# A change to a kernel

A Trainium2 kernel in raw Bass. Each change is traced through the code before it is run; then its result is given, and at the end why.

## The inputs

From the reference program:

~~~python
D_MODEL = 1024
BATCH = 1
SEQ = 512
DEPTH = 1
DEC_BATCH = 8
DEC_SEQ = 4
PAST_LEN = 2048
PAGE_SIZE = 128
HEAD_DIM = 64
HEADS_PER_GROUP = 8
DIL_GROUPS = ((128, 1), (512, 4), (2048, 16))
N_DIL = len(DIL_GROUPS)
N_ATTN_HEADS = N_DIL * HEADS_PER_GROUP
ATTN_WIDTH = N_ATTN_HEADS * HEAD_DIM
ATTN_OUT = HEADS_PER_GROUP * HEAD_DIM
ROT_DIM = HEAD_DIM // 4
ROPE_THETA = 500000.0
QUERY_BLOCK = 128
CONV_WIDTH = D_MODEL
CONV_K = 3
N_EXPERT_GROUPS = 4
EXPERTS_PER_GROUP = 4
TOP_K_IN_GROUP = 2
D_EXPERT = 512
RMS_EPS = 1e-6
IN_COLS = 3 * CONV_WIDTH + 3 * ATTN_WIDTH + 2 * D_MODEL
kernel_name = 'hybrid_conv_dilattn_hmoe_step'
~~~

The reference program's inputs, by name, type and shape:

~~~text
x_prompt: float32 [1, 512, 1024]
x_sample: float32 [8, 4, 1024]
cache_k1: float32 [1, 8, 128, 8, 64]
cache_v1: float32 [1, 8, 128, 8, 64]
cache_k2: float32 [1, 8, 512, 8, 64]
cache_v2: float32 [1, 8, 512, 8, 64]
cache_k3: float32 [1, 8, 2048, 8, 64]
cache_v3: float32 [1, 8, 2048, 8, 64]
state_conv: float32 [1, 8, 2, 1024]
c_prompt: float32 [1, 1024]
c_sample: float32 [8, 1024]
norm1_g: float32 [1, 1024]
norm2_g: float32 [1, 1024]
normf_g: float32 [1024]
w_ada: float32 [1, 1024, 6144]
b_ada: float32 [1, 6144]
w_in: float32 [1, 1024, 9728]
conv_w: float32 [1, 3, 1024]
w_conv_out: float32 [1, 1024, 1024]
w_attn_out: float32 [1, 512, 1024]
w_o: float32 [1, 1024, 1024]
w_rg: float32 [1, 1024, 4]
b_rg: float32 [1, 4]
w_re: float32 [1, 1024, 16]
b_re: float32 [1, 16]
w1: float32 [1, 4, 4, 1024, 512]
w3: float32 [1, 4, 4, 1024, 512]
w2: float32 [1, 4, 4, 512, 1024]
~~~

## The kernel

This version passes the check below. Parts that the changes do not touch are left out, as marked.

~~~python
from contextlib import ExitStack
import concourse.bass as bass
from concourse import mybir
F32 = mybir.dt.float32
F32R = mybir.dt.float32r
BF16 = mybir.dt.bfloat16
U16 = mybir.dt.uint16
I32 = mybir.dt.int32
ALU = mybir.AluOpType
ACT = mybir.ActivationFunctionType
AX = mybir.AxisListType
P = 128
D = 1024
KC = D // P
SEQ = 512
DEC_B, DEC_T = 8, 4
NS = DEC_B * DEC_T
NT = SEQ + NS
HALF = NT // 2
TILES = SEQ // P
# ... lines 21 to 23 left out
AC = HEADS * HD // P
WINDOWS = (128, 512, 2048)
# ... lines 26 to 32 left out
MAX_PAIRS = (MAX_TILES + 1) // 2
XTILES = 2 * MAX_PAIRS + 1
TABLE = 32
COUNT_STEPS = -(-NT // TS) - 1
COL_Q = 3 * D
COL_GC = COL_Q + 3 * GROUPS * AC * P
COL_GA = COL_GC + D
B_P = 9 * AC
A_P = 3 * KC
C_P = 4 * KC
D_P = KC
A0, C0 = B_P, B_P + A_P
D0 = C0 + C_P
N_P = D0 + D_P
RING = 4
LEAD = 3
BLOCK = 512
# ... lines 50 to 55 stand in the diff
UNITS = 2 * TILES
KEYS_P = SEQ + 2 * P
KEYS_S = 2 * SEQ + P + GROUPS * NS
ROT = 8
def _build(nc, x_prompt, x_sample, cache_k1, cache_v1, cache_k2, cache_v2, cache_k3, cache_v3,
           state_conv, c_prompt, c_sample, norm1_g, norm2_g, normf_g, w_ada, b_ada, w_in, conv_w,
           w_conv_out, w_attn_out, w_o, w_rg, b_rg, w_re, b_re, w1, w3, w2,
           k_ident, k_tri, k_sel, k_small, k_ropec, k_ropes, k_maskp, k_masks,
# ... lines 64 to 68 left out
    x_rows = nc.dram_tensor("x_rows", [XTILES * TS, D], F32, kind="Internal").ap()
# ... lines 70 to 72 left out
    class Region:
        def __init__(self, at):
            self.at = at
        def __call__(self, name, shape, dt=F32):
            n = 2 if dt in (BF16, U16) else 4
            for s in shape[1:]:
                n *= s
            t = nc.alloc_sbuf_tensor_at(name, shape, dt, offset=self.at)
            self.at += -(-n // 32) * 32
            assert self.at <= top, (name, self.at, top)
            return t
    keep = Region(base)
    ident = keep("ident", [P, P])
    small = keep("small", [P, 96])
    fold = keep("fold", [P, 32])
    cT = keep("cT", [P, KC, 32])
    stT = keep("stT", [P, KC, 2 * DEC_B])
    modT = keep("modT", [P, 5 * KC, 9])
    mrow = keep("mrow", [P, BLOCK])
    A1 = keep("A1", [P, KC, 9])
    A2 = keep("A2", [P, KC, 9])
    last2 = keep("last2", [P, KC, 2 + 2 * DEC_B])
    stat = keep("stat", [P, 8])
    rstd = keep("rstd", [P, 8])
    oT_at = keep.at
    oT = keep("oT", [P, AC, NT])
    yb_at = keep.at
    adar = Region(yb_at)("adar", [P, RING, 2, BLOCK])
    yb = keep("yb", [P, KC, NT])
    hHi = keep("hHi", [P, KC, NT], F32R)
    hraw = Region(keep.at)("hraw", [P, KC, NT])
    hLo = keep("hLo", [P, KC, NT], F32R)
    wraw = keep("wraw", [P, RING, KC, P])
    whi = keep("whi", [P, RING, KC, P], F32R)
    wlo = keep("wlo", [P, RING, KC, P], F32R)
    c_region = keep.at
# ... lines 109 to 122 stand in the diff
    maskp = r("maskp", [P, TILES, KEYS_P], U16)
    qT = r("qT", [P, 2, GROUPS, NT])
# ... lines 125 to 133 left out
    nb = r("nb", [P, 2])
    rs = r("rs", [P, 2])
    ri = r("ri", [P, 2])
    rope_at = r.at
# ... lines 138 to 140 left out
    r = Region(rope_at)
# ... lines 142 to 146 left out
    r = Region(keep.at)
    kvr = r("kvr", [P, RING, 4 * HEADS * HD])
    kTs_at = r.at
# ... lines 150 to 152 left out
    pTs_at = r.at
    pTs0 = r("pTs0", [P, 9, P])
    pTn0 = r("pTn0", [GROUPS * NS, P])
    masks = r("masks", [P, 2, KEYS_S], U16)
    sst = r("sst", [P, 2, 4])
    sample_end = r.at
    ltok = Region(pTs_at)("ltok", [2 + 2 * DEC_B, D])
    r = Region(kTs_at)
# ... lines 161 to 165 left out
    assert sample_end <= toks_at
    zrow = Region(top - 2048 - 64)("zrow", [P, 512])
    ybHi = Region(toks_at)("ybHi", [P, KC, NT], F32R)
    ybLo = Region(yb_at)("ybLo", [P, KC, NT], F32R)
    r = Region(c_region)
    mixLo = r("mixLo", [P, KC, NT], F32R)
    x2_at = r.at
# ... lines 173 to 178 left out
    r = Region(x2_at)
    x2 = r("x2", [P, TILES + 1, D])
    tokt = r("tokt", [P, 3, D])
    h2_at = r.at
# ... lines 183 to 197 left out
    sqj_at = r.at
    sqj = r("sqj", [P, TILES + 1, P], BF16)
    lgT = Region(sqj_at)("lgT", [20, 2, P])
    r = Region(h2_at)
    h2 = r("h2", [P, TILES + 1, D])
    lg_at = r.at
# ... lines 204 to 216 left out
    assert r.at <= toks_at
    r = Region(oT_at)
    e1 = r("e1", [P, 2, KC, DE])
    e3 = r("e3", [P, 2, KC, DE])
    e2_at = r.at
    e2 = r("e2", [P, 2, FC, D])
    h2T_at = r.at
    xg = r("xg", [TS, 2, D])
    xgT = r("xgT", [P, 2, KC, TS])
    sil = r("sil", [P, 2, FC, TS])
    hid_at = r.at
    hid = r("hid", [P, 2, FC, TS])
    hidLo = Region(hid_at)("hidLo", [P, 2, FC, TS], F32R)
    yev = r("yev", [TS, 2, D])
    assert r.at <= x2_at
    e2Lo = Region(e2_at)("e2Lo", [P, 2, FC, D], F32R)
    r = Region(h2_at)
    e2Hi = r("e2Hi", [P, FC, D], F32R)
    hidHi = r("hidHi", [P, FC, TS], F32R)
    assert r.at <= lg_at
    r = Region(h2T_at)
    h2T = r("h2T", [P, 2, KC, P])
    gate2 = r("gate2", [P, D])
    adar2 = r("adar2", [P, RING, 2, BLOCK])
    assert r.at <= x2_at
    r = Region(oT_at)
    ya = r("ya", [P, TILES + 1, D])
    yb2 = r("yb2", [P, TILES + 1, D])
    junk3 = r("junk3", [P, D])
    psum = nc.alloc_psum_tensor("psum", [P, 8, 512], F32)
# ... lines 247 to 253 left out
    wgc = win[:, :, COL_GC:COL_GC + D]
    wga = win[:, :, COL_GA:COL_GA + D]
    wo = w_o[0].rearrange("(k p) n -> p k n", p=P)
    w1_v = w1[0].rearrange("g e (k p) f -> (g e) p k f", p=P)
    w3_v = w3[0].rearrange("g e (k p) f -> (g e) p k f", p=P)
# ... lines 259 to 264 stand in the diff
        return wada[:, 2 * j:2 * j + 2, BLOCK * nb:BLOCK * nb + BLOCK]
    def piece_source(m):
        if m < A0:
            c, j = divmod(m, 9)
            g, kv = divmod(j, 3)
            col = COL_Q + GROUPS * AC * P * kv + AC * P * g + P * c
            return win[:, :, col:col + P]
        if m < C0:
            f, j = divmod(m - A0, 3)
            return win[:, :, D * j + P * f:D * j + P * f + P]
        assert m >= D0
        return wo[:, :, P * (m - D0):P * (m - D0) + P]
    def branch_source(j, cols):
        if j == 0:
            return wco[:, :, cols], wraw[:, 0]
        if j == 2:
            return wao[:, :, cols], wraw[:, 2, 0:AC]
        return (wgc if j == 1 else wga)[:, :, cols], wraw[:, j]
    kn_rows = nc.dram_tensor("kn_rows", [GROUPS, NS, AC * P], F32, kind="Internal").ap()
    vn_rows = nc.dram_tensor("vn_rows", [GROUPS, NS, AC * P], F32, kind="Internal").ap()
    SHIFTS = []
    for g in (2, 1):
# ... lines 287 to 289 left out
        for b in range(DEC_B):
            for kv in range(1 if g == 2 else 2):
                for i in range(parts):
                    src = caches[g][kv][0, b, DEC_T + i * n:DEC_T + (i + 1) * n].rearrange("r h d -> (r h d)")
                    dst = sample_kv[g][kv][0, b, i * n:(i + 1) * n].rearrange("r h d -> (r h d)")
                    SHIFTS.append((dst.rearrange("(x y) -> x y", x=64), src.rearrange("(x y) -> x y", x=64)))
    for kv in range(2):
        src = caches[0][kv][0, :, DEC_T:].rearrange("b r h d -> b (r h d)")
# ... lines 298 to 304 stand in the diff
    NEW_COL = 9 * P
    def cache_source(w):
        half, kv, j, g = kv_units[w]
# ... lines 308 to 326 left out
    with ExitStack() as ctx:
        def sem(name):
# ... lines 329 to 336 stand in the diff
        raw_in = [sem(f"raw_in{k}") for k in range(RING)]
        silu_done = sem("silu_done")
        first_T = sem("first_T")
        first_ev = sem("first_ev")
        ada_pe = sem("ada_pe")
# ... lines 342 to 348 left out
        xT_pe = sem("xT_pe")
# ... lines 350 to 355 left out
        lo_done = sem("lo_done")
# ... lines 357 to 381 left out
        o_ev = sem("o_ev")
        cu_done = sem("cu_done")
# ... lines 384 to 390 stand in the diff
        ktr_pe = sem("ktr_pe")
        ktr_act = sem("ktr_act")
# ... lines 393 to 414 left out
        late_in = sem("late_in")
# ... lines 416 to 437 left out
        xz_out = sem("xz_out")
# ... lines 439 to 450 left out
        ye_ev0 = sem("ye_ev0")
        ye_ev1 = sem("ye_ev1")
# ... lines 453 to 459 stand in the diff
        y_out = sem("y_out")
        kn_pe = sem("kn_pe")
# ... lines 462 to 474 left out
        def misc_use(G, part):
# ... lines 476 to 478 left out
            if part == 1:
                return G % 2 == 1 and m in ADA_AT
            return G % 2 == 0 and m - 1 in ADA_AT
        MISC = {(G, q): misc_before(G, q) for G in range(2 * C0) for q in range(3) if misc_use(G, q)}
        MISC_ALL = len(MISC)
        @block.sync
        def _(sp):
# ... lines 486 to 489 left out
            sp.dma_start(rows[48:56, :], norm1_g[0].rearrange("(c p) -> c p", p=P)).then_inc(cst_in, 16)
            sp.dma_start(rows[56:64, :], norm2_g[0].rearrange("(c p) -> c p", p=P)).then_inc(cst_in, 16)
# ... lines 492 to 527 stand in the diff
            for m in range(C0, C0 + RING):
                sp.wait_ge(lo_done, m - RING + 1)
                src, dst = branch_source(m - C0, slice(0, P))
                sp.dma_start(dst, src).then_inc(raw_in[m % RING], 16)
            sp.wait_ge(o_ev, UNITS * AC)
# ... lines 533 to 539 stand in the diff
                    done = 12 * h0 + 3 * j0 + (1, 2, 0).index(g0) + 1
                    if kv0 == 0:
# ... lines 542 to 544 left out
                src = cache_source(w)
                dst = kvr[:, w % RING, 0:kv_tiles(g) * 512]
                if g == 2:
                    dst = dst.rearrange("p (r n) -> p r n", n=512)
                sp.dma_start(dst, src).then_inc(kv_in[w % RING], 16)
            def shift_v3(b, j):
                n = (WINDOWS[2] - DEC_T) // 4
                src = cache_v3[0, b, DEC_T + j * n:DEC_T + (j + 1) * n].rearrange("b r h d -> (b r h d)")
                dst = v3_s[0, b, j * n:(j + 1) * n].rearrange("b r h d -> (b r h d)")
                sp.dma_start(dst.rearrange("(x y) -> x y", x=64), src.rearrange("(x y) -> x y", x=64))\
                    .then_inc(shift_out, 16)
            with sp.Fori(0, KC - 1) as f:
                for j in range(RING):
                    shift_v3(bass.ds(f, 1), j)
                    sp.wait_ge(lo_done, 4 * f + (C0 + j + 1))
                    src, dst = branch_source(j, bass.ds(f * P + P, P))
                    sp.dma_start(dst, src).then_inc(raw_in[j], 16)
            for m in range(D0, N_P):
                sp.wait_ge(lo_done, m - RING + 1)
                sp.dma_start(wraw[:, m % RING], piece_source(m)).then_inc(raw_in[m % RING], 16)
                if m == D0 + RING - 1:
                    sp.wait_ge(grp, 2 * D0)
                    sp.wait_ge(g_lo, 2 * KC)
                    for a in range(TILES):
                        for b in range(4):
                            sp.dma_start(x2[32 * b:32 * b + 32, a, :], xp_v[a, b]).then_inc(xr_in, 16)
                    sp.dma_start(x2[0:NS, TILES, :], xs_v).then_inc(xr_in, 16)
            sp.dma_start(tri[:, :], k_tri).then_inc(late_in, 16)
            sp.dma_start(cst[:, :], k_small).then_inc(late_in, 16)
            sp.dma_start(sel[:, :], k_sel).then_inc(late_in, 16)
            sp.dma_start(wr[:, :, 0:4], w_rg[0].rearrange("(k p) n -> p k n", p=P)).then_inc(late_in, 16)
            sp.dma_start(wr[:, :, 4:20], w_re[0].rearrange("(k p) n -> p k n", p=P)).then_inc(late_in, 16)
            sp.dma_start(br[:, 0:4], b_rg.to_broadcast([P, 4])).then_inc(late_in, 16)
            sp.dma_start(br[:, 4:20], b_re.to_broadcast([P, 16])).then_inc(late_in, 16)
# ... lines 579 to 584 left out
            sp.dma_start(gate2[0:NS, :], b_ada[0:1, 5 * D:6 * D].to_broadcast([NS, D])).then_inc(late_in, 16)
            for j in range(RING):
                sp.dma_start(adar2[:, j], ada_source(ADA_LAST[0], j)).then_inc(ada_in[0], 16)
# ... lines 588 to 590 left out
            sp.wait_ge(ada_pe, ADA_LAST[0] + 1)
            for j in range(RING):
                sp.dma_start(adar2[:, j], ada_source(ADA_LAST[1], j)).then_inc(ada_in[0], 16)
            sp.wait_ge(disp_out, 160)
# ... lines 595 to 601 stand in the diff
            sp.dma_start(xg[:, 0, :], x_rows[2 * TS:3 * TS, :]).then_inc(xg_in[0], 16)
            with sp.Fori(1, pairs) as jp:
# ... lines 604 to 622 left out
            sp.wait_ge(shift_out, 16 * (SHIFTS_AB + 4 * KC))
# ... lines 624 to 628 left out
        def _(pe):
# ... lines 630 to 638 left out
            def modulation(bank, ring):
                for kk in range(2):
                    for j in range(RING):
                        mm = pe.matmul(psum[NS * j:NS * j + NS, bank, :], cT[:, 2 * j + kk, :], ring[:, j, kk, :],
                                       start=(kk == 0), stop=(kk == 1))
                mm.then_inc(ada_pe, 1)
            def modulation_T(bank):
                for c in range(RING):
                    mm = pe.matmul(psum[:, bank, 16 * c:16 * c + 9], mrow[:, P * c:P * c + P], fold[:, 0:9],
# ... lines 648 to 664 stand in the diff
                if tt >= 2:
                    pe.wait_ge(xT_ev[0], tt - 1)
                    pe.wait_ge(xT_ev[1], tt - 1)
                for k in range(KC):
# ... lines 669 to 675 stand in the diff
            def project(m, slot, xhi, xlo, t, k_n=KC, free=None, fresh=False):
# ... lines 677 to 686 left out
            def keys_values_T(G):
# ... lines 688 to 691 left out
                if kind(m) == "k":
# ... lines 693 to 695 left out
                    src = kT[:, c % 2, g, :]
                else:
# ... lines 698 to 700 left out
                    src = vf[:, :]
                for a in range(TILES):
                    mm = pe.transpose(psum[:, BANK_KV, P * a:P * a + P], src[:, P * a:P * a + P], ident[:, :])
# ... lines 704 to 706 left out
                at = 0 if kind(m) == "k" else NS * g
                pe.matmul(psum[at:at + NS, BANK_MISC, 0:P], src[:, SEQ:NT], ident[:, :], start=True, stop=True)\
# ... lines 709 to 758 left out
            for G in range(2 * C0):
# ... lines 760 to 762 left out
                attend(G)
# ... lines 764 to 770 stand in the diff
                    modulation_T(BANK_MISC)
                if t == 0:
                    pe.wait_ge(lo_done, m + 1)
# ... lines 774 to 779 left out
            pe.wait_ge(bank_free[0], C0)
            pe.wait_ge(bank_free[1], C0)
# ... lines 782 to 853 left out
            with pe.Fori(0, KC) as f:
                for j in range(RING):
                    pe.wait_ge(lo_done, 4 * f + (C0 + j + 1))
# ... lines 857 to 859 left out
                    for t in range(2):
                        project(None, j, xhi, xlo, t, k_n=AC if j == 2 else KC, free=4 * f + (C0 + j))
# ... lines 862 to 869 left out
            for m in range(D0, N_P):
                pe.wait_ge(lo_done, m + 1)
# ... lines 872 to 876 left out
                if 1 <= f < 5:
# ... lines 878 to 880 left out
                    src, rows_n = (bcp, P) if f % 2 else (bcs, NS)
                    for k in range(KC):
                        mm = pe.transpose(psum[0:rows_n, 5 + k // 4, P * (k % 4):P * (k % 4) + P], src[:, k, :],
# ... lines 884 to 904 left out
            pe.wait_ge(late_in, 128)
# ... lines 906 to 918 left out
            router(TILES)
# ... lines 920 to 926 stand in the diff
            for tt in range(TILES + 1):
# ... lines 928 to 938 left out
            pe.wait_ge(mrow_done, len(ADA_FIRST) + 3)
# ... lines 940 to 958 left out
            with pe.Fori(0, pairs) as jp:
                for q in range(2):
# ... lines 961 to 974 left out
                    for n in range(2):
                        cols = slice(512 * n, 512 * n + 512)
                        pe.wait_ge(hi_done, 4 * jp + (N_P + 2 * q + n + 1))
                        pe.wait_ge(lo_done, 4 * jp + (N_P + 2 * q + n + 1))
# ... lines 979 to 984 left out
                                               start=(part == 0 and fc == 0), stop=(part == 2 and fc == FC - 1))
# ... lines 986 to 999 stand in the diff
                    act.wait_ge(sq_done, tt)
                act.activation(junk[0:n, :], xt[0:n, tt, :], ACT.Square,
                               accum_out=stat[0:n, tt:tt + 1]).then_inc(sq_done, 1)
# ... lines 1003 to 1011 stand in the diff
                    act.wait_ge(grp, pe_groups)
# ... lines 1013 to 1025 stand in the diff
                act.wait_ge(xT_ev[1], TILES + 1)
                for k in range(4 * half, 4 * half + 4):
                    act.activation(hHi[:, k, 0:SEQ], xT[:, k, 0:SEQ], ACT.Identity,
                                   bias=modT[:, k, 0:1], scale=A1[:, k, 0:1]).then_inc(hhi_done, 1)
                act.wait_ge(hsam_done, half + 1)
# ... lines 1031 to 1038 stand in the diff
                    if m + LEAD < C0:
                        split_hi_at(m + LEAD)
                    if 2 <= m < B_P + 2 and kind(m - 2) == "v":
# ... lines 1042 to 1047 left out
                        act.activation(Vt[:, c % 2, :, g, :], psum[:, BANK_KV, :].rearrange("p (a n) -> p a n", n=P),
                                       ACT.Copy).then_inc(vt_ev, 1)
                    step = step_of(G)
                    u = unit_at(step - 1)
                    if u:
# ... lines 1053 to 1055 left out
                        act.activation(pTa[:, :], psum[:, BANK_PT, 0:3 * P], ACT.Copy).then_inc(pta_ev, 1)
                    u = unit_at(step)
                    if u:
                        s = u[0] % 2
                        act.wait_ge(s_nb, u[0] + 1)
                        act.activation(pr[:, s], pr[:, s], ACT.Exp, bias=nb[:, s:s + 1], scale=SCALE,
                                       accum_out=rs[:, s:s + 1]).then_inc(s_exp, 1)
                if kind(m) == "b":
# ... lines 1064 to 1067 left out
                    act.activation(gb[:, t, :], psum[:, t, 0:HALF], ACT.Copy).then_inc(bank_free[t], 1)
                if kind(m) in "qkvu":
                    act.wait_ge(grp, G + 1)
                    if kind(m) in "qk":
# ... lines 1072 to 1074 left out
                        dst = rb[:, t, :]
                    elif kind(m) == "v":
                        if m >= 3:
                            act.wait_ge(kn_pe, 2 * (m // 3))
                        dst = vf[:, HALF * t:HALF * t + HALF]
                    else:
                        if m == A0:
                            act.wait_ge(rope_done, 4 * GROUPS * AC)
                        act.wait_ge(bank_free[t], m)
# ... lines 1084 to 1090 stand in the diff
                split_hi_at(m)
            act.wait_ge(yb_done, 2 * KC)
            for half in range(2):
                for n in range(0, 12 * AC, 2):
# ... lines 1095 to 1099 left out
                    act.activation(kTs[:, x % RING, 0:P * kv_tiles(g)], psum[:, 0, 0:P * kv_tiles(g)],
                                   ACT.Copy).then_inc(ktr_act, 1)
                    if half == 0 and n % 4 == 0 and n // 4 < KC:
                        act.activation(ybHi[:, n // 4, :], yb[:, n // 4, :], ACT.Copy).then_inc(yo_hi, 1)
# ... lines 1104 to 1108 left out
            act.activation(oHi[:, :, :], oT[:, :, :], ACT.Copy).then_inc(yo_hi, 1)
            with act.Fori(0, KC) as f:
                for j in range(RING):
                    split_hi(None, (j + LEAD) % RING, 16 * f + 16 * ((C0 + j + LEAD) // RING + 1), 8 * f + 2 * (C0 + j))
                    for t in range(2):
                        act.wait_ge(grp, 8 * f + (2 * (C0 + j) + t + 1))
# ... lines 1115 to 1118 left out
                        act.activation((gsg if j % 2 else gyc)[:, t, :], psum[:, t, 0:HALF],
                                       ACT.Sigmoid if j % 2 else ACT.Copy).then_inc(bank_free[t], 1)
            split_hi_at(D0 + LEAD)
            for f in range(KC):
                if D0 + LEAD + 1 + f < N_P:
                    split_hi_at(D0 + LEAD + 1 + f)
# ... lines 1125 to 1134 left out
            for tt in range(TILES + 1):
# ... lines 1136 to 1139 left out
                src = psum[:, 2 * (tt % 2):2 * (tt % 2) + 2, :].rearrange("p b (k n) -> p (b k) n", n=P)
                act.activation(h2T[:, tt % 2, :, 0:n], src[:, :, 0:n], ACT.Copy).then_inc(h2T_ev, 1)
# ... lines 1142 to 1150 left out
            with act.Fori(0, pairs) as jp:
                for q in range(2):
# ... lines 1153 to 1158 left out
                    for n in range(2):
                        cols = slice(512 * n, 512 * n + 512)
                        act.activation(e2Hi[:, :, cols], e2[:, q, :, cols], ACT.Copy).then_inc(hi_done, 1)
                    act.wait_ge(ye_pe, 4 * jp + (2 * q + 5))
                    act.wait_ge(ye_out[q], 16 * jp + 16)
                    act.activation(yev[:, q, 0:512], psum[0:TS, 6, :], ACT.Copy).then_inc(ye_ev0, 1)
# ... lines 1165 to 1167 left out
            def first_choice(tt):
                n = P if tt < TILES else NS
                act.wait_ge(yg_in[tt], 32)
                act.activation(ya[0:n, tt], ya[0:n, tt], ACT.Copy, scale=cw[0:n, 0, tt:tt + 1]).then_inc(ya_done, 1)
            first_choice(0)
            for tt in range(TILES + 2):
# ... lines 1174 to 1183 left out
                if tt:
# ... lines 1185 to 1187 left out
                    act.activation(x2[0:n, a, :], x2[0:n, a, :], ACT.Copy, scale=rstd[0:n, a:a + 1]).then_inc(xn_done, 1)
        @block.vector
        def _(dve):
# ... lines 1191 to 1207 left out
            def split_lo(slot, count):
                dve.wait_ge(hi_done, count)
                dve.tensor_tensor(wlo[:, slot], wraw[:, slot], whi[:, slot].bitcast(F32), ALU.subtract)\
                   .then_inc(lo_done, 1)
            def modulation_rows(i, bank):
                dve.wait_ge(ada_pe, i + 1)
# ... lines 1214 to 1216 left out
            def modulation_columns(i, blk, bank):
                dve.wait_ge(mT_pe, i + 1)
                return dve.tensor_tensor(modT[:, 4 * blk:4 * blk + 4, :],
                                         psum[:, bank, 0:64].rearrange("p (k n) -> p k n", n=16)[:, :, 0:9],
                                         small[:, 4 * blk:4 * blk + 4].unsqueeze(2).to_broadcast([P, 4, 9]), ALU.add)
            def first_modulation(i):
                modulation_rows(i, 4 + i % 2)
                modulation_columns(i, ADA_FIRST[i], 6 + i % 2).then_inc(ada_ev, 1)
            def modulate(half):
                ks = slice(4 * half, 4 * half + 4)
                dve.wait_ge(ada_ev, 2 * half + 2)
                own(dve.tensor_scalar(A1[:, ks, :], modT[:, KC + 4 * half:KC + 4 * half + 4, :], 1.0, None, ALU.add))
                dve.tensor_tensor(A1[:, ks, :], A1[:, ks, :],
                                  small[:, 48 + 4 * half:52 + 4 * half].unsqueeze(2).to_broadcast([P, 4, 9]),
                                  ALU.mult).then_inc(a1_done, 1)
                dve.wait_ge(a1_done, half + 1)
                dve.wait_ge(xT_ev[0], TILES + 1)
                dve.wait_ge(xT_ev[1], TILES + 1)
                src = xT[:, ks, SEQ:NT].rearrange("p k (b q) -> p k b q", q=DEC_T)
                dst = hraw[:, ks, SEQ:NT].rearrange("p k (b q) -> p k b q", q=DEC_T)
                shape = [P, 4, DEC_B, DEC_T]
                own(dve.tensor_tensor(dst, src, A1[:, ks, 1:9].unsqueeze(3).to_broadcast(shape), ALU.mult))
                dve.tensor_tensor(dst, dst, modT[:, ks, 1:9].unsqueeze(3).to_broadcast(shape), ALU.add)\
                   .then_inc(hsam_done, 1)
# ... lines 1241 to 1271 stand in the diff
                g, kv = divmod(j, 3)
                R = 4 * (m // 3) + 2 * kv + t
# ... lines 1274 to 1280 left out
            def conv(f, part):
                w = [small[:, 64 + KC * j + f:65 + KC * j + f] for j in range(3)]
                def tap(dst, src, j):
                    own(dve.scalar_tensor_tensor(dst, src, w[j], dst, ALU.mult, ALU.add))
# ... lines 1285 to 1311 left out
            for G in range(2 * C0):
# ... lines 1313 to 1332 left out
                if t == 0 and m + LEAD < C0:
                    split_lo((m + LEAD) % RING, m + LEAD + 1)
                if t == 0:
# ... lines 1336 to 1341 left out
                    u = unit_at(step)
                    if u:
# ... lines 1344 to 1350 stand in the diff
                            dve.wait_ge(s_exp, n - 1)
                        dve.tensor_tensor_reduce(out=pr[:, s], in0=score[:, 0:KEYS_P], in1=maskp[:, a].bitcast(BF16),
# ... lines 1353 to 1355 left out
                        dve.tensor_scalar(nb[:, s:s + 1], nmx[:, s:s + 1], -SCALE, None, ALU.mult).then_inc(s_nb, 1)
                else:
# ... lines 1358 to 1369 left out
                    if misc_use(G, 1):
                        blk = ADA_AT[m]
                        dve.wait_ge(ada_pe, blk + 1)
                        dve.wait_ge(mT_pe, blk)
                        dve.tensor_copy(mrow[:, :], psum[:, BANK_MISC, :]).then_inc(misc_ev, 1)
                if misc_use(G, 2):
                    blk = ADA_AT[m - 1]
# ... lines 1377 to 1402 left out
            for m in range(C0, C0 + LEAD):
# ... lines 1404 to 1408 left out
            for half in range(2):
                for n in range(1, 12 * AC, 2):
# ... lines 1411 to 1417 left out
                    if half == 0 and n % 4 == 3 and n // 4 < KC:
                        dve.wait_ge(yo_hi, n // 4 + 1)
                        dve.tensor_tensor(ybLo[:, n // 4, :], yb[:, n // 4, :], ybHi[:, n // 4, :].bitcast(F32),
# ... lines 1421 to 1427 stand in the diff
                                         op1=ALU.max, accum_out=sst[:, half, 0:1]).then_inc(ss_mx, 1)
                dve.wait_ge(ss_mx, half + 1)
                dve.tensor_scalar(sst[:, half, 1:2], sst[:, half, 0:1], -SCALE, None, ALU.mult).then_inc(ss_nb, 1)
            dve.wait_ge(conv_out, 32)
            for half in range(2):
# ... lines 1433 to 1446 left out
                for hh in range(2):
                    part = slice(HD * hh, HD * hh + HD)
                    src = psum[part, 4, 0:P].rearrange("p (k j n) -> p k j n", k=AC, j=4)[:, :, :, 4 * hh:4 * hh + 4]
                    dst = oT[part, :, SEQ + 16 * half:SEQ + 16 * half + 16].rearrange("p k (j q) -> p k j q", q=DEC_T)
                    dve.tensor_copy(dst, src).then_inc(so_ev, 1)
# ... lines 1452 to 1455 left out
            with dve.Fori(0, KC) as f:
                for j in range(RING):
                    split_lo((j + LEAD) % RING, 4 * f + (C0 + j + LEAD + 1))
                    for t in range(2):
                        if j == 1:
                            dve.wait_ge(bank_free[t], 4 * f + (C0 + 2))
                            dve.tensor_tensor(gm1[:, t, :], gsg[:, t, :], gyc[:, t, :], ALU.mult).then_inc(g_m1, 1)
                        if j == 3:
                            cols = slice(HALF * t, HALF * t + HALF)
                            dve.wait_ge(bank_free[t], 4 * f + (C0 + 4))
# ... lines 1466 to 1475 left out
            own(dve.tensor_tensor(A2[:, :, :], A2[:, :, :], small[:, 56:64].unsqueeze(2).to_broadcast([P, KC, 9]),
# ... lines 1477 to 1488 left out
            for m in range(D0, N_P):
                if m + LEAD < N_P:
# ... lines 1491 to 1510 left out
                if f < 4:
# ... lines 1512 to 1514 left out
                    if f % 2 == 0:
                        dve.tensor_copy(bcp[:, :, :], prm[:, :, 0:1].to_broadcast([P, KC, P])).then_inc(bc_done, 1)
# ... lines 1517 to 1530 left out
            dve.wait_ge(late_in, 128)
# ... lines 1532 to 1534 left out
            dve.tensor_scalar(stat[:, :], stat[:, :], 1.0 / D, EPS, ALU.mult, ALU.add).then_inc(ms_done, 1)
# ... lines 1536 to 1602 left out
            own(dve.tensor_tensor(cmpt[:, :, :], ends[0:1, 4].unsqueeze(1).to_broadcast(shape),
                                  cst[0:1, 32:32 + TABLE].unsqueeze(2).to_broadcast(shape), ALU.is_le))
# ... lines 1605 to 1609 left out
            own(dve.tensor_tensor(eidf[:, 32:32 + more], ends[0:1, 4, NE - 1:NE].to_broadcast([1, more]),
# ... lines 1611 to 1615 left out
            dve.wait_ge(ada_pe, 12)
            dve.wait_ge(late_in, 128)
# ... lines 1618 to 1640 left out
            dve.tensor_copy(tokt[:, 2, :], psum[:, 6:8, :].rearrange("p b n -> p (b n)")).then_inc(bcT_ev, 1)
# ... lines 1642 to 1645 left out
            with dve.Fori(0, pairs) as jp:
                for q in range(2):
                    for n in range(2):
                        cols = slice(512 * n, 512 * n + 512)
                        dve.wait_ge(hi_done, 4 * jp + (N_P + 2 * q + n + 1))
                        dve.tensor_tensor(e2Lo[:, q, :, cols], e2[:, q, :, cols], e2Hi[:, :, cols].bitcast(F32),
                                          ALU.subtract).then_inc(lo_done, 1)
# ... lines 1653 to 1664 left out
                    dve.wait_ge(xgT_pe, 2 * jp + (q + 3))
                    rows_T_copy(1 - q)
# ... lines 1667 to 1673 stand in the diff
                if tt <= TILES:
                    n = P if tt < TILES else NS
                    tab_ = tokt if tt < TILES else toks
# ... lines 1677 to 1680 left out
                if tt:
                    dve.wait_ge(f_sq, a + 1)
                    dve.tensor_scalar(stat[0:m, a:a + 1], stat[0:m, a:a + 1], 1.0 / D, EPS, ALU.mult, ALU.add)\
# ... lines 1684 to 1690 left out
                    dve.tensor_tensor(x2[0:n, tt, :], x2[0:n, tt, :], ya[0:n, tt], ALU.add).then_inc(f_mix, 1)
# ... lines 1692 to 1697 stand in the diff
                         for kv in range(2)] for g in range(GROUPS)]
            def store(g, kv, c, src, done):
                lo = 24 if g == 0 else 0
                for b in range(4):
                    pool.dma_start(prompt_v[g][kv][b][:, :, P * c:P * c + P], src[32 * b + lo:32 * b + 32])\
                        .then_inc(done, 16)
            rotated = 0
            for G in range(2 * B_P + 8):
                m, t = divmod(G, 2)
                if m < B_P and kind(m) in "qk":
# ... lines 1708 to 1714 stand in the diff
                    pool.tensor_tensor(t1[:, t, :], rb[:, t, :], ropec[:, cols], ALU.mult).then_inc(rot_done, 1)
                    pool.wait_ge(shuf_done, R + 1)
                    pool.tensor_tensor(shb[:, t, :], shb[:, t, :], ropes[:, cols], ALU.mult)\
# ... lines 1718 to 1750 left out
            for g in range(GROUPS):
                for kv, src in enumerate((kn_rows, vn_rows)):
                    dst = sample_kv[g][kv][0, :, WINDOWS[g] - DEC_T:].rearrange("b q h d -> b (q h d)")
                    pool.dma_start(dst, src[g].rearrange("(b q) n -> b (q n)", q=DEC_T)).then_inc(tail_out, 16)
            pool.wait_ge(lt_ev, 2)
# ... lines 1756 to 1762 stand in the diff
                for tt in range(TILES + 1):
# ... lines 1764 to 1771 left out
            for tt in range(TILES + 1):
                n = P if tt < TILES else NS
                for r_, dst in enumerate((ya, yb2)):
# ... lines 1775 to 1781 stand in the diff
                pool.tensor_tensor(x2[0:n, tt, :], x2[0:n, tt, :], tokt[0:n, 0, :], ALU.mult).then_inc(f_y, 1)
_INS = ['x_prompt', 'x_sample', 'cache_k1', 'cache_v1', 'cache_k2', 'cache_v2', 'cache_k3', 'cache_v3', 'state_conv',
        'c_prompt', 'c_sample', 'norm1_g', 'norm2_g', 'normf_g', 'w_ada', 'b_ada', 'w_in', 'conv_w', 'w_conv_out',
# ... lines 1785 to 1787 left out
_OUTS = [(1, SEQ, D), (DEC_B, DEC_T, D)] \
    + [_kv(1, min(w, SEQ)) for w in WINDOWS for _ in range(2)] + [(1, 1, 2, D)] \
    + [_kv(DEC_B, w) for w in WINDOWS for _ in range(2)] + [(1, DEC_B, 2, D)]
def _constants():
# ... lines 1792 to 1797 left out
    ropec = np.ones((P, NT), np.float32)
    ropes = np.zeros((P, NT), np.float32)
    for h in range(2):
        for i in range(ROT):
            for s, sign in ((0, -1.0), (ROT, 1.0)):
                ropec[HD * h + s + i] = np.cos(ang[:, i])
                ropes[HD * h + s + i] = sign * np.sin(ang[:, i])
    off = np.float32(-1.0e30)
    maskp = np.full((P, TILES, KEYS_P), off, np.float32)
    for a in range(TILES):
        tq = time[P * a:P * a + P][:, None]
        back = tq - time[None, :]
        maskp[:, a, 0:SEQ][(back >= 0) & (back <= WINDOWS[0])] = 0
        back = tq - time[P * a:P * a + P][None, :]
        for g, dil in ((1, 4), (2, 16)):
            view = maskp[:, a, SEQ + P * (g - 1):SEQ + P * g]
            view[(back >= 0) & (back % dil == 0) & (back <= WINDOWS[g])] = 0
    masks = np.full((P, 2, KEYS_S), off, np.float32)
    part = np.arange(P)
    j, q = part // NS, part % DEC_T
    row = np.arange(P)
    for half in range(2):
        m = masks[:, half]
# ... lines 1821 to 1841 left out
    return {
        "k_ident": np.eye(P, dtype=np.float32), "k_tri": np.triu(np.ones((P, P), np.float32), 1), "k_sel": sel,
        "k_small": small, "k_ropec": ropec, "k_ropes": ropes, "k_maskp": bf(maskp), "k_masks": bf(masks),
# ... lines 1845 to 1861 left out
~~~

## The check

Each version is built for the chip and then run in the instruction-level simulator with its race detector on. The run must end, and the outputs must be finite and agree with the reference within bounds. A version can fail by a data race, a semaphore race, a deadlock, NaN or inf, wrong values, a read of memory that it has not written, or a refusal by the build. The simulator fills memory that was never written with NaN and refuses most reads of bytes that still belong to an earlier tile.

## Change 1, to the kernel above

~~~diff
--- before.py
+++ after.py
@@ -50,6 +50,7 @@
 ADA_FIRST = (0, 2, 1, 3)
 ADA_MID = (4, 5, 6, 7, 8, 9)
 ADA_LAST = (10, 11)
+ADA_LEAD = 2
 ADA_AT = {5 * i + 3: nb for i, nb in enumerate(ADA_MID)}
 SLOTS_B = 2 * 9
 STEPS = 9
@@ -109,14 +110,19 @@
     QB = keep("QB", [P, GROUPS, AC, DEC_B, NS])
     kTn = keep("kTn", [P, GROUPS, AC, NS])
     Vn = keep("Vn", [GROUPS * NS, AC, P])
-    r = Region(keep.at)
-    xt = r("xt", [P, TILES + 1, D])
+    r = Region(oT_at)
     junk = r("junk", [P, D])
     ctok = r("ctok", [9, D])
+    assert r.at <= yb_at
+    r = Region(c_region)
+    adarD = r("adarD", [P, RING, 2, BLOCK])
+    xt = r("xt", [P, TILES + 1, D])
     sttok = r("sttok", [2 * DEC_B, D])
     rows = r("rows", [88, P])
     adarB = r("adarB", [P, RING, 2, BLOCK])
     xT = r("xT", [P, KC, NT])
+    adarC = r("adarC", [P, RING, 2, BLOCK])
+    first_rings = (adar, adarB, adarC, adarD)
     r = Region(keep.at)
     ropec = r("ropec", [P, NT])
     ropes = r("ropes", [P, NT])
@@ -259,6 +265,7 @@
     w2_v = w2[0].rearrange("g e (k p) f -> (g e) p k f", p=P)
     xp_v = x_prompt[0].rearrange("(n b a) d -> a b n d", b=4, a=TILES)
     yp_v = y_prompt[0].rearrange("(n b a) d -> a b n d", b=4, a=TILES)
+    xall_v = x_prompt[0].rearrange("(n b a) d -> b n a d", b=4, a=TILES)
     xs_v = x_sample.rearrange("b q d -> (b q) d")
     ys_v = y_sample.rearrange("b q d -> (b q) d")
     def ada_source(nb, j):
@@ -298,7 +305,8 @@
         dst = sample_kv[0][kv][0, :, 0:WINDOWS[0] - DEC_T].rearrange("b r h d -> b (r h d)")
         SHIFTS.append((dst.rearrange("b (x y) -> b x y", x=4), src.rearrange("b (x y) -> b x y", x=4)))
     SHIFTS_AB = len(SHIFTS)
-    assert SHIFTS_AB <= C0
+    ZERO_N = C0 - RING - SHIFTS_AB
+    assert ZERO_N >= 1
     kv_units = [(half, kv, j, g) for kv in range(2) for half in range(2) for j in range(4) for g in (1, 2, 0)]
     K_COL = {1: 0, 2: 4 * P, 0: 8 * P}
     K_TILE = {1: 0, 2: 4, 0: 8}
@@ -329,8 +337,8 @@
             return ctx.enter_context(nc.semaphore(name))
         cst_in = sem("cst_in")
         x_in = sem("x_in")
-        rope_in = sem("rope_in")
-        ada_in = [sem("ada_in0"), sem("ada_in1")]
+        table_in = sem("table_in")
+        ada_in = [sem(f"ada_in{k}") for k in range(4)]
         a1_done = sem("a1_done")
         xT_ev = [sem("xT_ev0"), sem("xT_ev1")]
         hsam_done = sem("hsam_done")
@@ -384,7 +392,6 @@
         yb_done = sem("yb_done")
         shift_out = sem("shift_out")
         conv_out = sem("conv_out")
-        mask_in = sem("mask_in")
         kv_in = [sem(f"kv_in{k}") for k in range(RING)]
         osm_done = sem("osm_done")
         orow_pe = sem("orow_pe")
@@ -453,7 +460,6 @@
         ye_out = [sem("ye_out0"), sem("ye_out1")]
         ya_done = sem("ya_done")
         yg_in = [sem(f"yg_in{k}") for k in range(TILES + 1)]
-        nf_in = sem("nf_in")
         f_mix = sem("f_mix")
         f_sq = sem("f_sq")
         f_y = sem("f_y")
@@ -492,36 +498,34 @@
             sp.dma_start(rows[64:88, :], conv_w[0].rearrange("j (c p) -> (j c) p", p=P)).then_inc(cst_in, 16)
             sp.dma_start(sttok[:, :], state_conv[0].rearrange("b r d -> (b r) d")).then_inc(cst_in, 16)
             for i, nb in enumerate(ADA_FIRST):
-                if i == 2:
-                    for m in range(RING):
-                        sp.dma_start(wraw[:, m], piece_source(m)).then_inc(raw_in[m], 16)
-                if i >= 2:
-                    sp.wait_ge(ada_pe, i - 1)
+                if i == 3:
+                    sp.dma_start(wraw[:, 0], piece_source(0)).then_inc(raw_in[0], 16)
                 for j in range(RING):
-                    sp.dma_start((adar, adarB)[i % 2][:, j], ada_source(nb, j))\
-                        .then_inc(ada_in[i % 2], 16)
-            for m in range(C0):
+                    sp.dma_start(first_rings[i][:, j], ada_source(nb, j)).then_inc(ada_in[i], 16)
+            for m in range(1, RING):
+                sp.dma_start(wraw[:, m], piece_source(m)).then_inc(raw_in[m], 16)
+            for m in range(RING, C0):
+                sp.wait_ge(lo_done, m - RING + 1)
+                sp.dma_start(wraw[:, m % RING], piece_source(m)).then_inc(raw_in[m % RING], 16)
                 if m == RING:
                     sp.wait_ge(hlo_done, KC)
                     sp.wait_ge(first_ev, 3)
-                    sp.dma_start(ropec[:, :], k_ropec).then_inc(rope_in, 16)
-                    sp.dma_start(ropes[:, :], k_ropes).then_inc(rope_in, 16)
-                    sp.dma_start(maskp[:, :, :], k_maskp).then_inc(rope_in, 16)
-                if m >= RING:
-                    sp.wait_ge(lo_done, m - RING + 1)
-                    sp.dma_start(wraw[:, m % RING], piece_source(m)).then_inc(raw_in[m % RING], 16)
-                if m + 2 in ADA_AT:
-                    nb = ADA_AT[m + 2]
-                    sp.wait_ge(ada_pe, nb)
-                    for j in range(RING):
+                    sp.dma_start(ropec[:, :], k_ropec).then_inc(table_in, 16)
+                    sp.dma_start(ropes[:, :], k_ropes).then_inc(table_in, 16)
+                    sp.dma_start(maskp[:, :, :], k_maskp).then_inc(table_in, 16)
+                for j in range(RING):
+                    if m - ADA_LEAD - j in ADA_AT:
+                        nb = ADA_AT[m - ADA_LEAD - j]
+                        if j == 0:
+                            sp.wait_ge(ada_pe, nb)
                         sp.dma_start(adar[:, j], ada_source(nb, j)).then_inc(ada_in[0], 16)
-                if m < SHIFTS_AB:
-                    dst, src = SHIFTS[m]
+                if m < SHIFTS_AB + RING:
+                    dst, src = SHIFTS[m - RING]
                     sp.dma_start(dst, src).then_inc(shift_out, 16)
                 else:
-                    if m == SHIFTS_AB:
+                    if m == SHIFTS_AB + RING:
                         sp.wait_ge(zrow_done, 1)
-                    n0, n1 = (XTILES * (m - SHIFTS_AB + n) // (C0 - SHIFTS_AB) for n in range(2))
+                    n0, n1 = (XTILES * (m - SHIFTS_AB - RING + n) // ZERO_N for n in range(2))
                     zdst = x_rows[TS * n0:TS * n1].rearrange("(p r) (o n) -> p (r o) n", p=TS, n=512)
                     zsrc = zrow[0:TS, :].rearrange("p (o n) -> p o n", o=1)
                     sp.dma_start(zdst, zsrc.to_broadcast([TS, 2 * (n1 - n0), 512])).then_inc(xz_out, 16)
@@ -533,7 +537,7 @@
             for k in range(2):
                 sp.wait_ge(k_out[k], 64 * (GROUPS * AC // 2))
                 sp.wait_ge(v_out[k], 64 * GROUPS * (AC // 2))
-            sp.dma_start(masks[:, :, :], k_masks).then_inc(mask_in, 16)
+            sp.dma_start(masks[:, :, :], k_masks).then_inc(table_in, 16)
             for w, (half, kv, j, g) in enumerate(kv_units):
                 if w >= RING:
                     h0, kv0, j0, g0 = kv_units[w - RING]
@@ -595,7 +599,7 @@
             sp.dma_start(xg[:, 0, :], x_rows[0:TS, :]).then_inc(xg_in[0], 16)
             sp.dma_start(xg[:, 1, :], x_rows[TS:2 * TS, :]).then_inc(xg_in[1], 16)
             sp.wait_ge(h2_done, TILES + 1)
-            sp.dma_start(tokt[:, 0, :], normf_g.rearrange("(a n) -> a n", a=1).to_broadcast([P, D])).then_inc(nf_in, 16)
+            sp.dma_start(tokt[:, 0, :], normf_g.rearrange("(a n) -> a n", a=1).to_broadcast([P, D])).then_inc(late_in, 16)
             sp.wait_ge(tab_done, 1)
             pairs = sp.value_load(tab[0:1, TABLE:TABLE + 1], min_val=NE // 2, max_val=MAX_PAIRS)
             sp.wait_ge(xgT_pe, 2)
@@ -648,17 +652,16 @@
                                    start=True, stop=True)
                 mm.then_inc(mT_pe, 1)
             def first_modulation(i):
-                pe.wait_ge(ada_in[i % 2], 64 * (i // 2 + 1))
+                pe.wait_ge(ada_in[i], 64)
                 if i >= 2:
                     pe.wait_ge(mrow_done, i - 1)
-                modulation(4 + i % 2, (adar, adarB)[i % 2])
+                modulation(4 + i % 2, first_rings[i])
                 pe.wait_ge(mrow_done, i + 1)
                 if i >= 2:
                     pe.wait_ge(ada_ev, i - 1)
                 modulation_T(6 + i % 2)
             pe.wait_ge(first_ev, 3)
-            for i in range(2):
-                first_modulation(i)
+            first_modulation(0)
             for tt in range(TILES + 1):
                 n = P if tt < TILES else NS
                 pe.wait_ge(xn_done, tt + 1)
@@ -669,7 +672,7 @@
                     mm = pe.transpose(psum[:, 2 * (tt % 2) + k // 4, P * (k % 4):P * (k % 4) + n],
                                       xt[0:n, tt, P * k:P * k + P], ident[0:n, 0:n])
                 mm.then_inc(xT_pe, 1)
-            for i in range(2, 4):
+            for i in range(1, 4):
                 first_modulation(i)
             pe.wait_ge(xT_ev[0], TILES + 1)
             pe.wait_ge(xT_ev[1], TILES + 1)
@@ -764,7 +767,7 @@
                 if misc_use(G, 1):
                     if MISC[G, 1] > 0:
                         pe.wait_ge(misc_ev, MISC[G, 1])
-                    pe.wait_ge(ada_in[0], 64 * (ADA_AT[m] - 1))
+                    pe.wait_ge(ada_in[0], 64 * (ADA_AT[m] - 2))
                     modulation(BANK_MISC, adar)
                 if misc_use(G, 2):
                     pe.wait_ge(misc_ev, MISC[G, 2])
@@ -920,7 +923,7 @@
             router_T(TILES - 1)
             router_T(TILES)
             def last_gate_rows(nb):
-                pe.wait_ge(ada_in[0], 64 * (nb - 1))
+                pe.wait_ge(ada_in[0], 64 * (nb - 2))
                 modulation(2 + nb - ADA_LAST[0], adar2)
             last_gate_rows(ADA_LAST[0])
             pe.wait_ge(oh_done, 1)
@@ -986,14 +989,13 @@
                         mm.then_inc(ye_pe, 1)
         @block.scalar
         def _(act):
-            for a in range(TILES):
-                for b in range(4):
-                    act.dma_start(xt[32 * b:32 * b + 32, a, :], xp_v[a, b]).then_inc(x_in, 16)
+            for b in range(4):
+                act.dma_start(xt[32 * b:32 * b + 32, 0:TILES, :], xall_v[b]).then_inc(x_in, 16)
             act.dma_start(xt[0:NS, TILES, :], xs_v).then_inc(x_in, 16)
             act.wait_ge(cst_in, 128)
             act.activation(ctok[:, :], ctok[:, :], ACT.Silu).then_inc(silu_done, 1)
             act.wait_ge(first_ev, 1)
-            act.wait_ge(x_in, 16 * (4 * TILES + 1))
+            act.wait_ge(x_in, 16 * 5)
             for tt in range(TILES + 1):
                 n = P if tt < TILES else NS
                 if tt:
@@ -1003,9 +1005,18 @@
             act.wait_ge(ms_done, 1)
             act.activation(rstd[:, :], stat[:, :], ACT.Sqrt).then_inc(sqrt_done, 1)
             act.wait_ge(rec_done, 1)
+            def x_columns(tt):
+                n = P if tt < TILES else NS
+                act.wait_ge(xT_pe, tt + 1)
+                act.activation(xT[:, 4:8, P * tt:P * tt + n],
+                               psum[:, 2 * (tt % 2) + 1, :].rearrange("p (k n) -> p k n", n=P)[:, :, 0:n],
+                               ACT.Copy).then_inc(xT_ev[1], 1)
             for tt in range(TILES + 1):
                 n = P if tt < TILES else NS
                 act.activation(xt[0:n, tt, :], xt[0:n, tt, :], ACT.Copy, scale=rstd[0:n, tt:tt + 1]).then_inc(xn_done, 1)
+                if tt >= 1:
+                    x_columns(tt - 1)
+            x_columns(TILES)
             def split_hi(m, slot, count, pe_groups):
                 act.wait_ge(raw_in[slot], count)
                 if pe_groups is not None:
@@ -1013,13 +1024,6 @@
                 act.activation(whi[:, slot], wraw[:, slot], ACT.Copy).then_inc(hi_done, 1)
             def split_hi_at(m):
                 split_hi(m, m % RING, 16 * (m // RING + 1), 2 * (m - RING + 1) if m >= RING else None)
-            for tt in range(TILES + 1):
-                n = P if tt < TILES else NS
-                act.wait_ge(xT_pe, tt + 1)
-                act.activation(xT[:, 4:8, P * tt:P * tt + n],
-                               psum[:, 2 * (tt % 2) + 1, :].rearrange("p (k n) -> p k n", n=P)[:, :, 0:n],
-                               ACT.Copy).then_inc(xT_ev[1], 1)
-            split_hi_at(0)
             for half in range(2):
                 act.wait_ge(a1_done, half + 1)
                 act.wait_ge(xT_ev[0], TILES + 1)
@@ -1031,8 +1035,9 @@
                 act.activation(hHi[:, 4 * half:4 * half + 4, SEQ:NT], hraw[:, 4 * half:4 * half + 4, SEQ:NT],
                                ACT.Copy).then_inc(hhi_done, 1)
                 if half == 0:
-                    for m in range(1, LEAD):
-                        split_hi_at(m)
+                    split_hi_at(0)
+            for m in range(1, LEAD):
+                split_hi_at(m)
             for G in range(2 * C0):
                 m, t = divmod(G, 2)
                 if t == 0:
@@ -1084,7 +1089,7 @@
                         dst = u_sb[:, t, :]
                     act.activation(dst, psum[:, t, 0:HALF], ACT.Copy).then_inc(bank_free[t], 1)
             act.wait_ge(lt_pe, 1)
-            act.wait_ge(mask_in, 16)
+            act.wait_ge(table_in, 64)
             for n in range(2):
                 act.activation(ltok[:, 512 * n:512 * n + 512], psum[0:18, 6 + n, :], ACT.Copy).then_inc(lt_ev, 1)
             for m in range(C0, C0 + LEAD):
@@ -1241,31 +1246,34 @@
                 for k in range(4 * half, 4 * half + 4):
                     dve.tensor_scalar(hraw[:, k, 0:SEQ], xT[:, k, 0:SEQ], A1[:, k, 0:1], modT[:, k, 0:1],
                                       ALU.mult, ALU.add).then_inc(hraw_done, 1)
+            def modulated_lo(half):
                 dve.wait_ge(hsam_done, half + 1)
                 dve.wait_ge(hhi_done, 5 * half + 5)
                 for k in range(4 * half, 4 * half + 4):
                     dve.wait_ge(hraw_done, k + 1)
                     dve.tensor_tensor(hLo[:, k, :], hraw[:, k, :], hHi[:, k, :].bitcast(F32), ALU.subtract)\
                        .then_inc(hlo_done, 1)
-            for i in range(2):
-                first_modulation(i)
             dve.wait_ge(sq_done, TILES + 1)
             dve.tensor_scalar(stat[:, :], stat[:, :], 1.0 / D, EPS, ALU.mult, ALU.add).then_inc(ms_done, 1)
             dve.wait_ge(sqrt_done, 1)
             dve.reciprocal(rstd[:, :], rstd[:, :]).then_inc(rec_done, 1)
+            first_modulation(0)
             for tt in range(TILES + 1):
                 n = P if tt < TILES else NS
                 dve.wait_ge(xT_pe, tt + 1)
                 dve.tensor_copy(xT[:, 0:4, P * tt:P * tt + n],
                                 psum[:, 2 * (tt % 2), :].rearrange("p (k n) -> p k n", n=P)[:, :, 0:n])\
                    .then_inc(xT_ev[0], 1)
+            first_modulation(1)
+            modulate(0)
+            first_modulation(2)
+            modulated_lo(0)
             split_lo(0, 1)
-            modulate(0)
-            for i in range(2, 4):
-                first_modulation(i)
+            first_modulation(3)
+            modulate(1)
+            modulated_lo(1)
             for m in range(1, LEAD):
                 split_lo(m, m + 1)
-            modulate(1)
             def rope_add(G):
                 m, t = divmod(G, 2)
                 c, j = divmod(m, 9)
@@ -1344,7 +1352,7 @@
                         n, c, a, h = u
                         s = n % 2
                         if n == 0:
-                            dve.wait_ge(rope_in, 48)
+                            dve.wait_ge(table_in, 48)
                         dve.wait_ge(s_pe, n + 1)
                         if n >= 2:
                             dve.wait_ge(ptb_pe, n - 1)
@@ -1421,7 +1429,7 @@
                                           ALU.subtract).then_inc(yo_lo, 1)
                     if half == 1 and n == 9:
                         normalise(0)
-                dve.wait_ge(mask_in, 16)
+                dve.wait_ge(table_in, 64)
                 dve.wait_ge(ssn_pe, half + 1)
                 dve.tensor_tensor_reduce(out=ps_[:, half], in0=score_s[half][:, 0:KEYS_S],
                                          in1=masks[:, half].bitcast(BF16), scale=1.0, scalar=NEG, op0=ALU.add,
@@ -1667,7 +1675,7 @@
                     dve.wait_ge(ye_pe, 4 * jp + (2 * q + 6))
                     dve.wait_ge(ye_out[q], 16 * jp + 16)
                     dve.tensor_copy(yev[:, q, 512:1024], psum[0:TS, 7, :]).then_inc(ye_ev1, 1)
-            dve.wait_ge(nf_in, 16)
+            dve.wait_ge(late_in, 144)
             for tt in range(TILES + 2):
                 a = tt - 1
                 m = P if a < TILES else NS
@@ -1692,6 +1700,7 @@
         @block.gpsimd
         def _(pool):
             pool.memset(zrow[:, :], 0.0).then_inc(zrow_done, 1)
+            pool.wait_ge(ada_pe, len(ADA_FIRST))
             pool.memset(QB[:, :, :, :, :], 0.0).then_inc(qb_zero, 1)
             pool.wait_ge(qb_zero, 1)
             prompt_v = [[prompt_kv[g][kv][0, 0].rearrange("(n b a) h d -> b n a (h d)", b=4, a=TILES)
@@ -1708,7 +1717,7 @@
                     R = 4 * (m // 3) + 2 * (m % 3) + t
                     cols = slice(HALF * t, HALF * t + HALF)
                     if R == 0:
-                        pool.wait_ge(rope_in, 48)
+                        pool.wait_ge(table_in, 48)
                     pool.wait_ge(bank_free[t], m + 1)
                     if R >= 2:
                         pool.wait_ge(rope_done, R - 1)
@@ -1756,7 +1765,7 @@
             pool.dma_start(conv_p[0, 0], ltok[0:2, :]).then_inc(conv_out, 16)
             pool.dma_start(conv_s[0].rearrange("b r c -> (b r) c"), ltok[2:18, :]).then_inc(conv_out, 16)
             pool.wait_ge(conv_out, 32)
-            pool.wait_ge(xz_out, 16 * (C0 - SHIFTS_AB))
+            pool.wait_ge(xz_out, 16 * ZERO_N)
             pool.wait_ge(slot_done, 1)
             pool.wait_ge(h2_done, TILES + 1)
             for r_ in range(2):
@@ -1775,7 +1784,7 @@
                     pool.indirect_dma_start(dst[0:n, tt], None, y_rows,
                                             bass.IndirectOffsetOnAxis(sloti[0:n, r_, tt:tt + 1], 0))\
                         .then_inc(yg_in[tt], 16)
-            pool.wait_ge(nf_in, 16)
+            pool.wait_ge(late_in, 144)
             for tt in range(TILES + 1):
                 n = P if tt < TILES else NS
                 pool.wait_ge(xn_done, TILES + 2 + tt)
~~~

### Trace

**Step 1. Hunks, in order.**
1. `ADA_LEAD = 2`.
2. `junk` and `ctok` move to `oT_at`. `adarD`, `xt`, `sttok`, `rows`, `adarB`, `xT` and `adarC` are laid from `c_region`, under QB, kTn and Vn.
3. `xall_v`.
4. `ZERO_N`.
5. `rope_in` and `mask_in` become `table_in`; `ada_in` has four semaphores; `nf_in` becomes `late_in`.
6. SP: four rings without waits; loop from RING; adar pieces spread over four trips; shifts and zero fills moved.
7. PE: `first_modulation(0)`, transposes, then 1 to 3; ada counts `nb - 2`.
8. ACT: five x DMAs; `x_columns` interleaved; `split_hi_at(0)` after half 0.
9. DVE: statistics first; modulations, `modulate`, `modulated_lo` and splits interleaved.
10. Pool: QB memset waits on `ada_pe`; new counts.

**Step 2. Space.** Keep up to `oT`: 512+384+128+1024+512+1440+2048+288+288+576+32+32 = 7264. The shown constants give AC = 4. `oT` 8704, `yb`, `hHi`, `hLo` 17408 each, `wraw`, `whi`, `wlo` 16384 each: `c_region` = base + 117344. The first-phase chain is 16384+20480+4096+512+16384+17408+16384 = 91648, ending at base + 208992. The Trainium skill's SBUF page gives about 208 KiB usable, 212992 bytes. `zrow` starts at top − 2112, which would be 210880. Is `adarC` under `zrow`, which Pool clears at once? Not if base is under 1888 and top is 212992. The lines that set base and top are left out, so a small doubt stays. `junk` plus `ctok` take 8192 of the 8704 bytes of `oT`, so that assert holds.

**Step 3. adarD under QB, kTn, Vn.** These take 12288+1536+2048 = 15872 bytes, so `adarD` covers them and 512 bytes past `keep.at`; `xt` starts after all three. Can the memset land on a ring still being loaded or read? `pool.wait_ge(ada_pe, len(ADA_FIRST))` needs 4, which only modulation 3 gives, and it waits on `ada_in[3]` at 64. The order is closed. kTn and Vn are filled from projections, behind all four first modulations on PE, whose matmuls complete in order.

**Step 4. Tables over the first-phase buffers.** ropec, ropes and maskp wait for `hlo_done` 8 and `first_ev` 3. `hlo_done` 8 comes after `first_modulation(3)` on DVE (`ada_pe` 4), after `hhi_done` 10 (ACT has read `xT`), and after all transposes. So `xt`, `xT` and the rings are dead. `oT` is written by attention, long after the squares.

**Step 5. x load.** `xall_v[b]` is [32, 4, D]; the target `xt[32b:32b+32, 0:4, :]` has the same shape. Four DMAs plus the sample one give 80, as awaited.

**Step 6. PE, ACT and DVE start-up.** DVE first waits for `sq_done` 5, which needs no modulation; then `ms_done`, `sqrt_done`, `rec_done`. PE modulation 0 fills bank 4, and DVE rows 0 frees it to go on to bank 6.
Transposes: tile 0 uses banks 0 and 1, tile 1 banks 2 and 3. Tile 2 needs both `xT_ev` at 1. ACT writes xn 0, xn 1, then `x_columns(0)`, which needs `xT_pe` 1; of the xn writes, that needs only xn 0. Tile 4 needs `xT_ev` 3: ACT does `x_columns(2)` in trip 3 and xn 4 in trip 4. No cycle.

**Step 7. Later modulations.** Could `mrow` be overwritten while PE reads it? DVE `modulation_columns(i)` waits for `mT_pe` i+1 before rows i+1. PE 2 reuses bank 4 after `mrow_done` 1 and bank 6 after `ada_ev` 1. PE 3 reuses bank 5 after `mrow_done` 2 and bank 7 after `ada_ev` 2.
`ADA_FIRST` is 0, 2, 1, 3, so after 0 and 1 modT columns 0–3 and 8–11 exist, which is what `modulate(0)` reads, with `ada_ev` 2. Modulation 2 writes columns 4–7 while ACT reads 0–3: disjoint.
`modulated_lo(0)` waits `hhi_done` 5, from ACT half 0; `split_lo(0, 1)` waits `hi_done` 1, which ACT gives right after half 0 from `raw_in[0]`, loaded without a wait. `modulate(1)` has `ada_ev` 4, from modulations 1 and 3, and gives `a1_done` 2 before `modulated_lo(1)` waits 10. Splits 1 and 2 follow on both engines. PE modulation 3 waits for DVE rows 3, which wait only on these. No deadlock.

**Step 8. Middle adar loads.** `ADA_AT` is 3:4, 8:5, 13:6, 18:7, 23:8, 28:9. The test `m - ADA_LEAD - j` puts block 4 at SP trips 5, 6, 7, 8, which looks later than its use at m=3. SP runs ahead, though: trip 8 needs `lo_done` 5, the split of piece 4, made at DVE trip m=1, and its ACT half needs `grp` 2. PE at G=7 therefore gets its pieces. `ada_in[0]` is then 64+64 = 128 = 64·(4−2).
Block 5 at trip 10 waits `ada_pe` 5, given at PE m=3, which needs no piece 10. Last, block 9: trips 30 to 33, `lo_done` 30, DVE trip 26, with PE at m=28 and past it. Blocks 10 and 11 expect 512 and 576: 1+6+1 = 8 loads, then 9. `j == 0` comes first, so its wait covers the other three pieces. `yb` is written from m=38, after the last read.

**Step 9. Shared semaphores.** Can `table_in` 48 be met by masks? Masks are issued after `o_ev` and `k_out`, which need both 48-waits passed, so no. 64 needs all four DMAs.
`late_in`: seven shown loads and gate2 make 128. normf comes after `disp_out` 160, hence after the router and its 128 wait; any later 128 wait is already met. 144 is full. Lines 579 to 584 are left out, but a 128 wait agrees with eight.

**Step 10. Zero fills.** The old assert and four parts of group 2 suit SHIFTS_AB = 50 (lines partly left out); `ZERO_N` = 6, trips 54 to 59, last n1 = XTILES. Shifts run in trips 4 to 53, all 50. `xz_out` waits 16·ZERO_N, and `zrow_done` is awaited at the first.

**Step 11. Forecast.** No fault follows from the printed lines. The riskiest new access is `adarD` beneath QB, closed by `pool.wait_ge(ada_pe, len(ADA_FIRST))`. What remains is the thin gap between `adarC` and `zrow`, where base and top are not shown. The version is expected to pass.

Verdict before the run: it passes the check (chance of passing: 84 in 100).

### Result

The version passed the check. It also gave the right result on a Trainium2 chip.

## Why change 1 passed

A near version failed with a semaphore race:

~~~text
SemaphoreRace: Activation (I-7743) waits for semaphore $102 table_in >= 64, which can be met part-way through SP (I-423) (incremented it to 112): on hardware the wait may pass before all of it has landed.
~~~

From that version to this one:

~~~diff
--- before.py
+++ after.py
@@ -538,5 +538,5 @@
                 sp.wait_ge(k_out[k], 64 * (GROUPS * AC // 2))
                 sp.wait_ge(v_out[k], 64 * GROUPS * (AC // 2))
-            sp.dma_start(masks[:, :, :], k_masks).then_inc(table_in, 64)
+            sp.dma_start(masks[:, :, :], k_masks).then_inc(table_in, 16)
             for w, (half, kv, j, g) in enumerate(kv_units):
                 if w >= RING:
~~~

The easiest place to break is the merged semaphore. The loads of `ropec`, `ropes` and `maskp` add 3 × 16 = 48 to `table_in`. The masks load adds 16, so `act.wait_ge(table_in, 64)` and `dve.wait_ge(table_in, 64)` need all four full increments. The 48 waits cannot be met by the masks load, because it is issued only after `o_ev` and `k_out`, whose work lies behind both 48 waits.

The line that holds this is `sp.dma_start(masks[:, :, :], k_masks).then_inc(table_in, 16)`. With 64 there, the final value becomes 48 + 64 = 112. The wait at 64 then lies inside one DMA's increment, which is what the message says: `table_in >= 64`, met part-way through I-423, "incremented it to 112". I-423 is therefore the masks load.

The deciding rule is in the message. The Trainium skill's DMA page agrees: only the full count means all data landed, and for a load issued from SP, as here, an increment above 16 has its excess added by the sequencer. The wait named is Activation's; DVE's `tensor_tensor_reduce` is the printed reader of `masks`, and likely the one that would meet missing data. The near version's behaviour on a chip was not run.

The kernel before the change used a separate `mask_in` with a wait of 16.

The trace in hindsight. The forecast was right. Step 9 decided it: "64 needs all four DMAs", with 48 + 16 = 64.

Step 7 is false in "from modulations 1 and 3": `ADA_FIRST` is (0, 2, 1, 3), so the columns read by `modulate(1)` come from blocks 1 and 3, which are modulations 2 and 3. Step 8 is false in "with PE at m=28 and past it": `lo_done` 30 needs piece 29, whose ACT split waits `grp` 52, so PE need only have finished m=25.

Step 2's base and top, step 9's total of eight `late_in` loads (the seven printed and the printed `gate2` load, if lines 579 to 584 add none), and step 10's SHIFTS_AB of 50 leaned on left-out lines. The passing run settles the doubt about `adarC` and `zrow`.

To carry over. When several DMA loads are merged onto one semaphore, add up every increment and check that each wait equals a sum of whole increments and that no later load can meet an earlier wait.
